# A change to a kernel

A Trainium2 kernel in raw Bass. Each change is traced through the code before it is run; then its result is given, and at the end why.

## The inputs

From the reference program:

~~~python
D_MODEL = 1024
BATCH = 1
SEQ = 256
DEPTH = 2
GRID_W = 64
CTX_LEN = 256
HEAD_DIM = 64
ATTN_WIDTH = D_MODEL // 2
N_Q_HEADS = ATTN_WIDTH // HEAD_DIM
N_KV_HEADS = 2
Q_GROUP = N_Q_HEADS // N_KV_HEADS
KV_WIDTH = N_KV_HEADS * HEAD_DIM
ATTN_SCALE = HEAD_DIM ** -0.5
Q_BLOCK = 128
ROPE_THETA = 10000.0
POOL_WINDOWS = (2, 4, 8, 16)
POOL_WIDTH = D_MODEL - ATTN_WIDTH
POOL_GROUP_DIM = POOL_WIDTH // len(POOL_WINDOWS)
IN_A_WIDTH = ATTN_WIDTH + 2 * KV_WIDTH + POOL_WIDTH
OUT_A_WIDTH = ATTN_WIDTH + POOL_WIDTH
CHUNK = 128
GMLP_WIDTH = D_MODEL
GMLP_GROUPS = 8
GMLP_GROUP_DIM = GMLP_WIDTH // GMLP_GROUPS
D_FF = 2816
N_MOD = 9
EPS = 1e-6
N_EVEN = (DEPTH + 1) // 2
N_ODD = DEPTH // 2
CHUNK_2 = 64
ROPE_BASE = 10000.0
RET_HEADS = 4
RET_DIM = 128
RET_VDIM = 128
ATT_HEADS = 8
ATT_DIM = 64
ATT_LEFT_CHUNKS = 8
REL_CLIP = 128
REL_SIZE = CHUNK_2 - 1 + REL_CLIP + 1
SB_HEADS = 16
SB_DIM = 64
SB_BLOCK = 128
N_EXPERTS = 16
N_GROUPS = 4
TOP_K = 2
D_EXPERT = 512
def setup_inputs(seed=0):
    out = dict(first_inputs(seed))
    for name, value in second_inputs(seed + 1).items():
        if name != "x":
            out[name + "_2"] = value
    return out
def setup_inputs(seed=0):
    import zlib
    import numpy as np
    out = dict(_drawn_inputs(seed))
    spreads = {}
    factors = {'qk_norm_g': 5.309,
     'norm1_g_2': 4.371,
     'att_q_norm_g_2': 5.34,
     'att_k_norm_g_2': 7.848,
     'att_rel_bias_2': 3.883}
    for name, (base, spread) in spreads.items():
        noise = np.random.default_rng([zlib.crc32(name.encode()), seed]).standard_normal(out[name].shape)
        drawn = base * np.exp(spread * noise) if base else spread * noise
        out[name] = __import__('jax').numpy.asarray(drawn.astype(out[name].dtype))
    for name, factor in factors.items():
        out[name] = (out[name] * factor).astype(out[name].dtype)
    return out
~~~

## The kernel

This version passes the check below. Parts that the changes do not touch are left out, as marked.

~~~python
from contextlib import ExitStack
import numpy as np
import concourse.bass as bass
from concourse import mybir
ALU = mybir.AluOpType
ACT = mybir.ActivationFunctionType
AX = mybir.AxisListType
F32 = mybir.dt.float32
F32R = mybir.dt.float32r
P = 128
D = 1024
KT = D // P
S = 256
TT = S // P
FF = 2816
FT = FF // P
GRID_W = 64
THETA = 10000.0
# ... lines 19 to 25 left out
UW = KT * 2 * P
CAP = 96
# ... lines 28 to 34 left out
SLOTS = 4
BANK = 512
SIGMOID, SQRT, EXP_LN, GELU, SILU = 2, 3, 6, 11, 18
# ... lines 38 to 48 left out
FFN_UNITS = [("up", i) for i in range(4)]
# ... lines 50 to 53 left out
Y_BANK = ((4, 0), (4, 1), (5, 0), (5, 1), (6, 0), (6, 1), (7, 0), (2, 0))
# ... lines 55 to 87 left out
)
UNIT0 = {}
_u = 0
# ... lines 91 to 96 stand in the diff
O_FIRST = {"q": 0, "k": 4, "v": 8}
O_SCORES = (4, 6, 8, 10, 14, 15, 18, 19)
O_SUMS = tuple(n + 3 for n in O_SCORES)
O_OUT = (10, 12, 20, 21, 22, 23, 24, 25)
O_STEPS = 27
LIN0 = {"a_in": 0, "a_out": 5, "c_in": 9, "c_out": 17, "e_in": 21, "e_out": 35, "o_in": 39, "o_out": 51}
HEAD0 = {"a": 0, "e": 3, "r": 7}
ROT0 = {"a": 0, "e": 3}
HEAD_NORMS = {"a": (3, 4), "e": (4, 4), "r": (2, 0)}
ROT_BANK_A = (2, 3, 0)
LIN_TILE0 = {"a_in": 0, "c_in": 6, "e_in": 14, "o_in": 28}
UPDATES = {"load": 0, "down0": 16, "a_out": 24, "down1": 32, "down2": 40, "c_out": 48, "down3": 56, "e_out": 64,
           "moe0": 72, "o_out": 80, "moe1": 88}
SPLIT0, _u = {}, 0
# ... lines 111 to 113 left out
    SPLIT0[_name] = _u
# ... lines 115 to 130 left out
TAB, _c = {}, 0
for _name, _n in _TABS:
    TAB[_name] = slice(_c, _c + _n)
    _c += _n
NTABS = _c
NORMS = ((2 * S, 0, 0, 1, 0, "load"), (2 * S, 0, 3, 4, 1, "down0"), (S, 0, 6, 7, 2, "a_out"),
# ... lines 137 to 173 left out
    inv = THETA ** (-np.arange(0, 32, 2) / 32.0)
# ... lines 175 to 177 left out
    inv = THETA ** (-np.arange(0, P, 2) / float(P))
# ... lines 179 to 189 left out
    decay = np.stack([np.where(seen, g ** d, 0.0) * P ** -0.5 for g in gamma])
# ... lines 191 to 194 left out
    before = np.concatenate([strict, np.ones((P, P)), strict], 1)
# ... lines 196 to 203 left out
    def wait(self):
        self.eng.wait_ge(self.sem, self.n)
# ... lines 206 to 219 left out
def wait(eng, sem, value):
    if not isinstance(value, int) or value > 0:
        eng.wait_ge(sem, value)
def row(ap, i):
    return ap[:, bass.ds(i, 1), :].rearrange("p a n -> p (a n)")
def program(nc, x_in, cols_in, tabs_in, pool_w_in, w_sp_in, b_sp_in, router_in, router_b_in, rel_in,
            mod_w, mod_dual, mod_rows, up_w, down_w, lin_w, moe_w, ext_dram, out):
    with ExitStack() as ctx:
# ... lines 228 to 231 left out
        def rounded(name, at, shape):
            return nc.alloc_sbuf_tensor_at(name, shape, F32R, offset=at)
        ring_at = -(-nc.sbuf_base // 32) * 32
        ring = sb("ring", [P, SLOTS, FT * P])
# ... lines 236 to 245 left out
        SG_at = -(-nc.sbuf_base // 32) * 32
        SG = sb("SG", [P, 4, BANK])
        CAT_at = -(-nc.sbuf_base // 32) * 32
        CAT = sb("CAT", [P, KT, S])
        CB_at = -(-nc.sbuf_base // 32) * 32
        CB = sb("CB", [P, NE, S])
        cols = sb("cols", [P, NCOLS])
        tabs_at = -(-nc.sbuf_base // 32) * 32
# ... lines 254 to 256 left out
        w_sp = sb("w_sp", [P, 8, P])
        b_sp_at = -(-nc.sbuf_base // 32) * 32
        b_sp = sb("b_sp", [P, 8, P])
# ... lines 260 to 267 left out
        roots = sb("roots", [P, 2, 2 * S])
# ... lines 269 to 271 left out
        small = sb("small", [P, 64])
        eps = sb("eps", [P, 1])
        work = sb("work", [P, 24, 32])
        combT = rs[0:NE, 0:S]
        PS = ctx.enter_context(nc.psum_tensor("PS", [P, 8, BANK], F32))
        full = [sem(f"weights_full{s}") for s in range(SLOTS)]
        moe_full = [sem(f"moe_full{s}") for s in range(MOE_SLOTS)]
        unit_done = sem("unit_done")
# ... lines 280 to 284 left out
        ld_first, ld_rest, ld_ext, bias_masked = sem("ld_first"), sem("ld_rest"), sem("ld_ext"), sem("bias_masked")
# ... lines 286 to 294 left out
        lin_ready = sem("lin_ready")
        hsq_ready, hms_psum, hn_ready = (
            sem(n) for n in ("hsq_ready", "hms_psum", "hn_ready"))
        rot_psum, rot_ready = sem("rot_psum"), sem("rot_ready")
        pool_psum, pool_ready, poolw_psum = sem("pool_psum"), sem("pool_ready"), sem("poolw_psum")
        at_biased = sem("at_biased")
        at_scores, at_max, at_exp, at_probs, at_tpsum, at_tready, at_out, at_kept = (
            sem(n) for n in ("at_scores", "at_max", "at_exp", "at_probs", "at_tpsum", "at_tready",
                             "at_out", "at_kept"))
        cat_ready = sem("cat_ready")
        v_sums, v_ready, sv_psum = sem("v_sums"), sem("v_ready"), sem("sv_psum")
        v_squared, v_summed = sem("v_squared"), sem("v_summed")
        re_scores, re_decayed, re_out, re_kept = (
# ... lines 308 to 313 left out
        w_high, w_low = sem("w_high"), sem("w_low")
# ... lines 315 to 323 left out
        hr_ready = sem("hr_ready")
# ... lines 325 to 327 left out
        def tab(name):
            return tabs[:, TAB[name]]
        def col(name):
            return cols[:, COL[name]]
# ... lines 332 to 334 left out
        def landed(u):
            return 16 * ((u - (6 * NE if u >= UNIT0["o_in"] else 0)) // SLOTS + 1)
# ... lines 337 to 352 left out
        IN_HIGH = [rounded(f"IN_HIGH{i}", G_at + (7168 + UW * i) * 4, [P, UW])[:, :] for i in range(2)]
        def by_tile(ap):
            return ap.rearrange("p (k c) -> p k c", k=KT)
# ... lines 356 to 361 stand in the diff
            v = g_flat[:, at:at + n]
            if len(shape) == 1:
                return v
            if len(shape) == 2:
                return v.rearrange("p (a b) -> p a b", a=shape[0])
            return v.rearrange("p (a b c) -> p a b c", a=shape[0], b=shape[1])
        A_QK, A_SQ, A_R = scratch(0, 1536), scratch(1536, 1536), scratch(3072, 1536)
        A_V, A_P, A_POOLED = scratch(4608, 4, P), scratch(5120, TT, 512), scratch(6144, 4, S)
        PROBS, PT = scratch(7168, 6, 512), scratch(10240, 2, 512)
        C_U, C_V, C_T = scratch(0, 8, S), scratch(2048, TT, D), scratch(4096, 8, S)
# ... lines 372 to 379 stand in the diff
        def at_width(which, t):
            return 4 * P if which == "a" else (t + 1) * P
        def at_col(what, s, n=1):
            first = {"top": 40, "neg": 46, "sum": 52, "inv": 58}[what] + s % 6
            return small[:, first:first + n]
# ... lines 385 to 419 left out
        at = 2 * KT * WIDE
# ... lines 421 to 432 left out
        PLACE_W = small[:, 26:28]
# ... lines 434 to 464 left out
        def _(sp):
            def load(u, g, turns, count, width, src):
                if isinstance(count, int) and UNIT0["o_in"] <= count - 1 < UNIT0["o_in"] + SLOTS:
                    count = UNIT0["moe0"] + SLOTS + 1 + O_IN_TAKES[u % SLOTS]
                wait(sp, unit_done, count - SLOTS)
                dst = ring[:, u % SLOTS, 0:width]
                if len(src.shape) == 3:
                    dst = dst.rearrange("p (d n) -> p d n", d=src.shape[1])
                sp.dma_start(dst, src).then_inc(full[u % SLOTS], 16)
            def source(w, i):
                return w[bass.ds(i, 1)].rearrange("a p n -> p (a n)")
            def stream(name, n, w, first, width=UW, peel=0):
                u0 = UNIT0[name]
                repeat(sp, n, SLOTS, lambda g, s, i: load(u0 + s, g, 1, i + (u0 + 1), width,
                                                          source(w, i + first)), peel)
# ... lines 480 to 493 left out
            def ffn(f):
                lead, first = 2, UNIT0["ffn%d" % f if f else "up0"]
                def unit(i):
# ... lines 497 to 503 left out
                    kind, at = FFN_UNITS[i]
# ... lines 505 to 515 left out
            def moe(l):
                u0 = UNIT0[f"moe{l}"]
                for p, (e, i) in enumerate(MOE_ORDER):
                    free = u0 + p - MOE_SLOTS + 1 if p >= MOE_SLOTS else u0 - SLOTS + MOE_TAKES[moe_slot(l, p)] + 1
                    sp.wait_ge(unit_done, free)
                    sp.dma_start(moe_ring[:, moe_slot(l, p), :], moe_w[6 * (NE * l + e) + i])\
                        .then_inc(moe_full[moe_slot(l, p)], 16)
            def rest_pass(l):
# ... lines 524 to 526 left out
                with sp.If(sp.value_load(over[0:1, 0:1], min_val=0, max_val=1) > 0):
                    sp.wait_ge(unit_done, u0 + NE * 6)
                    def body(g, s, i):
                        wait(sp, sems["unit"], i - 3)
                        sp.dma_start(ring[:, s, 0:UW], source(moe_w, i + NE * 6 * l)).then_inc(sems[f"full{s}"], 16)
                    repeat(sp, NE * 6, SLOTS, body, peel=1)
                    sp.wait_ge(sems["unit"], NE * 6)
# ... lines 534 to 536 left out
            stream("a_out", 4, lin_w, LIN0["a_out"])
            ffn(1)
            ffn(2)
# ... lines 540 to 546 stand in the diff
            for i, (kind, c) in enumerate(O_UNITS):
                load(UNIT0["o_in"] + i, 0, 0, UNIT0["o_in"] + i + 1, UW, source(lin_w, LIN0["o_in"] + O_FIRST[kind] + c))
            stream("o_out", 4, lin_w, LIN0["o_out"])
# ... lines 550 to 557 left out
        def _(pe):
            mm, tr = pe.matmul, pe.transpose
            def arrived(u, g=0, turns=0):
                pe.wait_ge(full[u % SLOTS], g * (16 * turns) + landed(u))
            def mod_unit(i):
# ... lines 563 to 566 left out
                last.then_inc(unit_done, 1)
# ... lines 568 to 612 left out
            def mean_square(n, d):
                pe.wait_ge(sq_ready, KT * n + d + 1)
                N = NORMS[n][0]
# ... lines 616 to 752 left out
            def lead_products(name, n, bank=0):
                pairs = in_pairs(name, 0, in_high(name, 0))
                for k in range(KT):
                    (h_split if name in SPLIT0 else h_arrived)(n, k)
                    for c in range(2):
                        for j, (w, h) in enumerate(pairs):
                            last = mm(PS[:, bank, c * S:(c + 1) * S], w[:, k, c * P:(c + 1) * P], h[:, k, :],
                                      start=(k + c + j == 0), stop=(k == KT - 1 and j == len(pairs) - 1),
                                      skip_group_check=True)
                return last
            def in_products(name, i, s, dst, weights_move, at):
                pairs = in_pairs(name, i, in_high(name, i))
                for k in range(KT):
                    for j, (w, h) in enumerate(pairs):
                        a, b = (h[:, k, at], w[:, k, :]) if weights_move else (w[:, k, at], h[:, k, :])
                        last = mm(dst, a, b, start=(k + j == 0), stop=(k + j == KT + len(pairs) - 2))
                return last
# ... lines 770 to 787 left out
            def by_tokens(name, n, unit, tile):
                t0 = LIN_TILE0[name] + tile
                def body(g, s, i):
                    in_arrived(name, unit, g, s, i)
                    wait(pe, lin_ready, i + (t0 - 3))
                    for t in range(TT):
                        last = in_products(name, unit + i, s, PS[:, (tile + s) % 4, t * S:(t + 1) * S], True,
                                           slice(t * P, (t + 1) * P))
                    last.then_inc(unit_done, 1)
                repeat(pe, n, SLOTS, body)
# ... lines 798 to 820 left out
            def head_norm(which, sq, mean, chunks=None):
                n, bank = HEAD_NORMS[which]
                for c in chunks or range(n):
                    pe.wait_ge(hsq_ready, HEAD0[which] + c + 1)
                    mm(PS[:, bank + c, :], tab(mean), sq[:, c * BANK:(c + 1) * BANK], start=True, stop=True)\
                        .then_inc(hms_psum, 1)
            def rotation(src, width, rot):
                for c in range(0, width, BANK):
                    n = min(BANK, width - c)
                    mm(PS[:, c // BANK, 0:n], tab(rot), src[:, c:c + n], start=True, stop=True)\
                        .then_inc(rot_psum, 1)
            def attention(which, behind_two=None):
                first = 0 if which == "a" else 16
                for r in range(11):
# ... lines 835 to 865 left out
                    if r >= 3:
# ... lines 867 to 872 left out
                        for k in range(keys):
                            for half in range(2):
# ... lines 875 to 878 left out
                                last = mm(PS[64 * half:64 * half + 64, 6 + i % 2, t * P:(t + 1) * P], v,
                                          PT[:, half, k * P:(k + 1) * P], start=(k == 0), stop=(k == keys - 1),
                                          skip_group_check=True)
                        last.then_inc(at_out, 2)
            def mixer_a():
# ... lines 884 to 894 left out
                def turn_pairs(c):
                    at = slice(c * BANK, min((c + 1) * BANK, 5 * S))
                    pe.wait_ge(hn_ready, c + 1)
                    mm(PS[:, ROT_BANK_A[c], 0:at.stop - at.start], tab("rot_axial"), A_QK[:, at], start=True, stop=True)\
                        .then_inc(rot_psum, 1)
# ... lines 900 to 912 left out
                pe.wait_ge(lin_ready, 6)
# ... lines 914 to 921 left out
                pe.wait_ge(rot_ready, 3)
# ... lines 923 to 929 left out
                pe.wait_ge(at_kept, 4)
                out_proj("a_out", 2)
            def mixer_c():
                by_features("c_in", 4, 0, 0, 4)
                by_tokens("c_in", 4, 4, 4)
                for g in range(8):
                    if g % 4 == 0:
                        pe.wait_ge(v_ready, g // 2 + 2)
                    for t in range(TT):
                        last = mm(PS[:, 4 + g // 2, (g % 2) * S + t * P:(g % 2) * S + (t + 1) * P],
                                  C_V[:, t, g * P:(g + 1) * P], w_sp[:, g, :], start=True, stop=True)
                    if g % 2:
# ... lines 942 to 985 stand in the diff
                        pe.wait_ge(sb_z, p)
                    for cut, keys, queries in ((slice(0, S), slice(0, P), slice(0, S)), (slice(S, S + P), slice(P, S), slice(P, S))):
                        for half in range(2):
# ... lines 989 to 1001 left out
                def pair_out(p):
                    pe.wait_ge(lin_ready, t0 + O_AT["v", p // 2] + 1)
# ... lines 1004 to 1007 left out
                    for t, cut, keys in ((0, slice(0, S), slice(0, S)), (1, slice(P, S), slice(S, S + P))):
                        for half in range(2):
                            at = 128 * p + 64 * half
                            last = mm(PS[64 * half:64 * half + 64, 4 + p % 2, cut], O_V[:, t, at:at + 64], a[:, half, keys],
                                      start=(t == 0), stop=(t == 1), skip_group_check=True)
# ... lines 1013 to 1019 stand in the diff
                        pair_sums(O_SUMS.index(n))
                    if n in O_SCORES:
# ... lines 1022 to 1216 left out
                            last.then_inc(sems["unit"], 1)
# ... lines 1218 to 1227 left out
                            last.then_inc(sems["unit"], 1)
# ... lines 1229 to 1246 left out
        def _(act):
            line = Line(act, act_line)
            af = act.activation
            def load_table(number):
                act.add_instruction(mybir.InstLoadActFuncSet(name=nc.get_next_instruction_name(), ins=[], outs=[],
                                                             act_func_set_id=number))
# ... lines 1253 to 1316 left out
            def split_in(name, i):
                u = UNIT0[name] + i
                act.wait_ge(full[u % SLOTS], landed(u))
                early = i < 2 and name != "o_in"
                act.wait_ge(unit_done, u - 3 if early else max(UNIT0[name], u - 1))
                af(in_high(name, i), by_tile(ring[:, u % SLOTS, 0:UW]), ACT.Copy).then_inc(w_high, 1)
# ... lines 1323 to 1408 left out
            def attention(which):
                first = 0 if which == "a" else 16
                cat0 = 0 if which == "a" else 4
                for r in range(11):
                    if r < 8:
                        W = at_width(which, r % 2)
                        for s in (2 * r, 2 * r + 1):
# ... lines 1416 to 1419 left out
                            af(PROBS[:, s % 6, 0:W], src, ACT.Exp, scale=(0.125 if which == "a" else 1.0),
                               bias=at_col("neg", s), accum_out=at_col("sum", s)).then_inc(at_exp, 1)
                    if 2 <= r <= 9:
                        q = r - 2
                        W = at_width(which, q % 2)
# ... lines 1425 to 1433 left out
            def mixer_a():
                def square(c):
                    w = slice(c * BANK, (c + 1) * BANK)
                    act.wait_ge(lin_ready, c + 1)
                    af(A_SQ[:, w], A_QK[:, w], ACT.Square).then_inc(hsq_ready, 1)
# ... lines 1439 to 1449 left out
                for c in range(2):
                    af(A_POOLED[:, 2 * c:2 * c + 2, :], PS[:, 4 + c, :].rearrange("p (g n) -> p g n", g=2),
                       ACT.Copy).then_inc(pool_ready, 1)
                attention("a")
                out_parts(2, at_kept, 4, cat_ready, 1)
            def mixer_c():
                for t in range(4):
                    evacuate("c_in", t, t, C_U[:, 2 * t:2 * t + 2, :], func=ACT.Gelu_apprx_tanh)
                for t in range(4):
                    cut = slice(t * S, (t + 1) * S)
                    evacuate("c_in", 4 + t, 4 + t, C_V[:, :, cut], func=ACT.Gelu_apprx_tanh)
                    act.wait_ge(lin_ready, LIN_TILE0["c_in"] + 5 + t)
                    for i in range(TT):
                        last = af(C_SQ[:, i, cut], C_V[:, i, cut], ACT.Square, accum_out=small[:, 4 * i + t:4 * i + t + 1])
                    last.then_inc(v_squared, 1)
                act.wait_ge(v_summed, 1)
# ... lines 1466 to 1488 stand in the diff
                    kind, c = O_UNITS[i]
                    act.wait_ge(unit_done, UNIT0["o_in"] + i + 1)
                    src = PS[:, 6 + i % 2, :].rearrange("p (t n) -> p t n", t=2)
# ... lines 1492 to 1496 left out
                    last.then_inc(lin_ready, 1)
                def split_o(i):
                    u = UNIT0["o_in"] + i
                    act.wait_ge(full[u % SLOTS], landed(u))
                    act.wait_ge(unit_done, max(UNIT0["o_in"], u - 2))
                    af(in_high("o_in", i), by_tile(ring[:, u % SLOTS, 0:UW]), ACT.Copy).then_inc(w_high, 1)
                def softplus(p):
# ... lines 1504 to 1508 left out
                    line.wait()
                    line(af(e, e, ACT.Exp, scale=-1.0))
                    line.wait()
                    af(e, e, ACT.Ln, bias=1.0).then_inc(sb_log, 1)
                def weights(p):
                    a = o_work("z", p)
                    act.wait_ge(sb_w, p + 1)
                    af(a, a, ACT.Exp).then_inc(sb_a, 1)
                def kept(p):
                    act.wait_ge(sb_out, p + 1)
                    af(CAT[:, p, :], PS[:, 4 + p % 2, 0:S], ACT.Copy).then_inc(sb_kept, 1)
# ... lines 1520 to 1559 left out
                def outputs(e):
                    act.wait_ge(mo_tready, e0 + e + 1)
                    for n in range(2):
                        if e == NE - 1 and n == 0:
                            act.wait_ge(y_half, l + 1)
                        else:
                            act.wait_ge(unit_done, u0 + MOE_AT[e, 5] + 1)
                        af(YGH[0:CAP, n * BANK:(n + 1) * BANK], PS[0:CAP, n, :], ACT.Copy,
                           scale=PLACE_W[0:CAP, e % 2:e % 2 + 1]).then_inc(mo_yhigh, 1)
# ... lines 1569 to 1574 left out
                def turned(e):
                    act.wait_ge(mo_gtpsum, e0 + e + 1)
                    af(GXH[:, :], PS[:, 0, 0:ET * CAP], ACT.Copy).then_inc(mo_gthigh, 1)
# ... lines 1578 to 1624 left out
                            act.wait_ge(sems["unit"], e * 6 + (f + 1))
# ... lines 1626 to 1681 left out
        def _(dve):
# ... lines 1683 to 1759 left out
            def split_in(name, units):
                for i in units:
                    u = UNIT0[name] + i
                    dve.wait_ge(w_high, SPLIT0[name] + i + 1)
                    tt(by_tile(ring_low[:, u % SLOTS, 0:UW]), by_tile(ring[:, u % SLOTS, 0:UW]), in_high(name, i),
                       ALU.subtract).then_inc(w_low, 1)
# ... lines 1766 to 1852 left out
            def gate_columns(f):
                N = NORMS[FFNS[f][0]][0]
# ... lines 1855 to 1934 left out
            def attention(which, behind_two=None):
# ... lines 1936 to 1938 left out
                for r in range(9):
                    if which == "a" and r == 2:
                        behind_two()
                    if r < 8:
                        W = at_width(which, r % 2)
                        for s in (2 * r, 2 * r + 1):
                            dve.wait_ge(at_scores, first + s + 1)
                            if which == "e":
                                if s >= 6:
                                    dve.wait_ge(at_tpsum, first + s - 5)
                                c0 = P if r % 2 == 0 else 0
# ... lines 1950 to 1953 left out
                                line(dve.tensor_reduce(at_col("top", s), PS[:, s % 4, 0:W], AX.X, ALU.max))
# ... lines 1955 to 1959 left out
                    if r >= 1:
                        q = r - 1
                        W = at_width(which, q % 2)
# ... lines 1963 to 1968 left out
            def mixer_a():
# ... lines 1970 to 1973 left out
                def pooled():
# ... lines 1975 to 1978 left out
                    last.then_inc(cat_ready, 1)
                attention("a", pooled)
                add_out("a_out", 0, 5, 2)
            def mixer_c():
# ... lines 1983 to 1988 left out
                line.wait()
                for half in range(2):
                    for t in range(TT):
                        v = C_V[:, t, half * BANK:(half + 1) * BANK]
                        ts(v, v, small[:, 20 + t:21 + t], None, ALU.mult).then_inc(v_ready, 1)
                def gated(g):
                    dve.wait_ge(dve_line, line.n - (1 if g < 7 else 0))
                    last = dve.tensor_tensor(CAT[:, g, :], C_T[:, g, :], C_U[:, g, :], ALU.mult)
                    if g == 7:
                        last.then_inc(cat_ready, 1)
                for g in range(8):
# ... lines 2000 to 2004 left out
                             in1=b_sp[:, g, :].unsqueeze(1).to_broadcast([P, TT, P]), op0=ALU.mult, op1=ALU.add))
                    if g:
                        gated(g - 1)
# ... lines 2008 to 2030 stand in the diff
                    dve.wait_ge(sb_scores, p + 1)
                    if p >= 6:
# ... lines 2033 to 2035 left out
                def logs(p):
                    z, l = o_work("z", p), o_work("l", p)
                    dve.wait_ge(sb_log, p + 1)
                    stt(out=l, in0=z, scalar=0.0, in1=l, op0=ALU.max, op1=ALU.add).then_inc(sb_l, 1)
# ... lines 2040 to 2141 left out
                def outputs(e):
                    for n in range(2):
                        dve.wait_ge(mo_yhigh, 2 * (e0 + e) + n + 1)
                        w = slice(n * BANK, (n + 1) * BANK)
                        stt(out=YGL[0:CAP, w], in0=PS[0:CAP, n, :], scalar=PLACE_W[0:CAP, e % 2:e % 2 + 1],
                            in1=YGH[0:CAP, w], op0=ALU.mult, op1=ALU.subtract).then_inc(mo_y, 1)
                def gated(e, f):
                    dve.wait_ge(mo_silu, 4 * (e0 + e) + f + 1)
                    w = slice(f * P, (f + 1) * P)
                    if f == 0 and e0 + e:
                        dve.wait_ge(mo_gtpsum, e0 + e)
                    tt(GT[0:CAP, w], GATE[0:CAP, w], PS[0:CAP, 2 + f % 2, P:2 * P], ALU.mult)\
                        .then_inc(mo_g, 1)
                def turned(e):
                    dve.wait_ge(mo_gthigh, e0 + e + 1)
                    tt(GXL[:, :], PS[:, 0, 0:ET * CAP], GXH[:, :], ALU.subtract).then_inc(mo_gtready, 1)
# ... lines 2158 to 2208 left out
                            wait(dve, sems["unit"], e * 6 - 6)
# ... lines 2210 to 2240 left out
    both = np.stack([gate, up], 1).reshape(KT, P, 2, m // P, P)
# ... lines 2242 to 2297 left out
~~~

## The check

Each version is built for the chip and then run in the instruction-level simulator with its race detector on. The run must end, and the outputs must be finite and agree with the reference within bounds. A version can fail by a data race, a semaphore race, a deadlock, NaN or inf, wrong values, a read of memory that it has not written, or a refusal by the build. The simulator fills memory that was never written with NaN and refuses most reads of bytes that still belong to an earlier tile.

## Change 1, to the kernel above

~~~diff
--- before.py
+++ after.py
@@ -91,6 +91,21 @@
 for _name, _n in UNITS:
     UNIT0[_name] = _u
     _u += _n
+E_UNITS = (("aq", 0), ("ak", 0), ("aq", 1), ("ak", 1), ("av", 0), ("av", 1), ("rq", 0), ("rk", 0), ("rq", 1), ("rk", 1),
+           ("rv", 0), ("rv", 1), ("rg", 0), ("rg", 1))
+E_AT = {unit: i for i, unit in enumerate(E_UNITS)}
+E_FIRST = {"rq": 0, "rk": 2, "aq": 4, "ak": 6, "rg": 8, "rv": 10, "av": 12}
+E_COLS = {"rq": 0, "rk": 1024, "aq": 2048, "ak": 3072}
+E_BUFFER = {2: 0, 3: 1, 4: 2, 5: 0, 6: 1, 7: 2, 8: 0, 9: 1, 10: 0, 11: 1, 12: 0, 13: 1}
+E_BEFORE = {5: 2, 6: 3, 7: 4, 8: 5, 9: 6, 10: 8, 11: 9, 12: 10, 13: 11}
+E_SPLIT_AT = {2 * (i - 2) if i < 10 else 2 * (i - 1): i for i in E_BUFFER}
+E_SCORES = (7, 9, 10, 12, 13, 15, 16, 18)
+E_TURNS = tuple(n + 2 for n in E_SCORES)
+E_OUT = tuple(n + 4 for n in E_SCORES)
+E_MEANS, E_ROTATIONS = (2, 4, 6, 8), (14, 16, 18, 20)
+E_RET_SCORES, E_RET_OUT, E_RET_MEANS = (18, 20, 22, 22), (22, 24), (23, 25)
+E_RET_BANK, E_RET_OUT_BANK = (5, 5, 0, 1), (5, 2)
+E_STEPS = 28
 O_UNITS = (("q", 0), ("k", 0), ("q", 1), ("k", 1), ("v", 0), ("q", 2), ("k", 2), ("q", 3), ("k", 3), ("v", 1),
            ("v", 2), ("v", 3))
 O_AT = {unit: i for i, unit in enumerate(O_UNITS)}
@@ -356,6 +371,8 @@
         def in_high(name, i):
             if name == "o_in":
                 return by_tile(O_HIGH[i % 3])
+            if name == "e_in" and i >= 2:
+                return by_tile(E_HIGH[E_BUFFER[i]])
             return by_tile(FFN_HIGH[2 + i] if i < 2 else IN_HIGH[(i + 1) % 2])
         def scratch(at, *shape):
             n = int(np.prod(shape))
@@ -372,8 +389,16 @@
         C_SQ = CAT[:, :, :].rearrange("p a b -> p (a b)").rearrange("p (t n) -> p t n", t=TT)
         E_QK, E_G = scratch(0, 4096), scratch(4096, 1024)
         E_V = scratch(5120, TT, 1024)
-        E_T, E_R = scratch(7168, 2048), scratch(9216, 2048)
+        E_T = scratch(9728, 1024)
+        E_PROBS, E_PT = scratch(7168, 6, S), scratch(8704, 4, S)
+        w_sp_flat, b_sp_flat = (ap[:, :, :].rearrange("p a b -> p (a b)") for ap in (w_sp, b_sp))
+        E_SQ = [roots[:, i, :] for i in range(2)]
+        E_WIDE = (b_sp_flat[:, BANK:2 * BANK], w_sp_flat[:, BANK:2 * BANK])
+        E_ROT_T, E_ROT_R = w_sp_flat[:, 0:BANK], b_sp_flat[:, 0:BANK]
         BIAS = CB[:, 0:8, :]
+        E_HIGH = (rounded("E_HIGH0", CB_at + 8 * S * 4, [P, UW])[:, :],
+                  rounded("E_HIGH1", tabs_at + TAB["pool"].start * 4, [P, UW])[:, :],
+                  rounded("E_HIGH2", SG_at, [P, UW])[:, :])
         CAT_LOW = by_tile(FFN_HIGH[3])
         OUT_HIGH = [h_parts[:, 4 * i:4 * i + 4, :].rearrange("p a b -> p (a b)").rearrange("p (k c) -> p k c", k=KT)
                     for i in range(2)]
@@ -540,7 +565,8 @@
             stream("c_in", 8, lin_w, LIN0["c_in"])
             stream("c_out", 4, lin_w, LIN0["c_out"])
             ffn(3)
-            stream("e_in", 14, lin_w, LIN0["e_in"])
+            for i, (kind, c) in enumerate(E_UNITS):
+                load(UNIT0["e_in"] + i, 0, 0, UNIT0["e_in"] + i + 1, UW, source(lin_w, LIN0["e_in"] + E_FIRST[kind] + c))
             stream("e_out", 4, lin_w, LIN0["e_out"])
             moe(0)
             rest_pass(0)
@@ -942,44 +968,120 @@
                         last.then_inc(sv_psum, 1)
                 pe.wait_ge(cat_ready, 2)
                 out_proj("c_out", 5)
+            def half_unit(name, units, after, i, c):
+                bank = 6 + i % 2
+                if c == 0:
+                    pe.wait_ge(w_low, SPLIT0[name] + i + 1)
+                    if i >= 2:
+                        pe.wait_ge(lin_ready, LIN_TILE0[name] + i - 1)
+                if i == 0:
+                    last = lead_products(name, after, bank) if c == 0 else None
+                else:
+                    last = in_products(name, i, 0, PS[:, bank, c * S:(c + 1) * S], units[i][0].endswith("v"),
+                                       slice(c * P, (c + 1) * P))
+                if last is not None and (c or i == 0):
+                    last.then_inc(unit_done, 1)
             def mixer_e():
-                by_features("e_in", 10, 0, 0, 6)
-                by_tokens("e_in", 4, 10, 10)
-                pe.wait_ge(lin_ready, LIN_TILE0["e_in"] + 14)
-                rotation(E_QK, 2048, "rot_half")
-                pe.wait_ge(rot_ready, 7)
-                head_norm("e", E_T, "mean64")
-                for h in range(4):
+                t0 = LIN_TILE0["e_in"]
+                halves = (slice(0, 64), slice(64, 128))
+                def scores(r):
+                    i, t = r // 2, r % 2
+                    W, q0, k0 = at_width("e", t), 2048 + i * S + t * P, 3072 + i * S
+                    pe.wait_ge(hn_ready, HEAD0["e"] + 2 * (i // 2) + 2)
+                    for half in range(2):
+                        if r:
+                            pe.wait_ge(at_biased, 2 * r - 1 + half)
+                        mm(PS[:, half, 0:W], E_QK[halves[half], q0:q0 + P], E_QK[halves[half], k0:k0 + W], start=True,
+                           stop=True).then_inc(at_scores, 1)
+                def turns(r):
+                    for half in range(2):
+                        s = 2 * r + half
+                        pe.wait_ge(at_probs, 16 + s + 1)
+                        if r and half == 0:
+                            pe.wait_ge(at_tready, 16 + 2 * r)
+                        for k in range(r % 2 + 1):
+                            last = mm(PS[:, 2, half * S + k * P:half * S + (k + 1) * P], E_PROBS[:, s % 6, k * P:(k + 1) * P],
+                                      tab("flip"), start=True, stop=True)
+                        last.then_inc(at_tpsum, 1)
+                def outputs(r):
+                    i, t = r // 2, r % 2
+                    pe.wait_ge(lin_ready, t0 + E_AT["av", i // 2] + 1)
+                    pe.wait_ge(at_tready, 16 + 2 * r + 2)
+                    if t == 0 and i:
+                        pe.wait_ge(at_kept, 4 + i)
+                    for k in range(t + 1):
+                        for half in range(2):
+                            at = 512 + (2 * i + half) * 64
+                            last = mm(PS[halves[half], 3, t * P:(t + 1) * P], E_V[:, k, at:at + 64],
+                                      E_PT[:, 2 * (r % 2) + half, k * P:(k + 1) * P], start=(k == 0), stop=(k == t),
+                                      skip_group_check=True)
+                    last.then_inc(at_out, 2)
+                def mean_squares(c):
+                    pe.wait_ge(hsq_ready, HEAD0["e"] + c + 1)
+                    if c:
+                        pe.wait_ge(hr_ready, HEAD0["e"] + c)
+                    mm(PS[:, 4, :], tab("mean64"), E_SQ[c % 2], start=True, stop=True).then_inc(hms_psum, 1)
+                def turn_pairs(c):
+                    kind, h = E_UNITS[6 + c]
+                    at = E_COLS[kind] + h * BANK
+                    pe.wait_ge(lin_ready, t0 + 6 + c + 1)
+                    if c == 0:
+                        pe.wait_ge(hr_ready, HEAD0["e"] + 4)
+                    else:
+                        pe.wait_ge(rot_ready, ROT0["e"] + c)
+                    mm(PS[:, 4, :], tab("rot_half"), E_QK[:, at:at + BANK], start=True, stop=True).then_inc(rot_psum, 1)
+                def retention_scores(h):
+                    pe.wait_ge(rot_ready, ROT0["e"] + 2 * (h // 2) + 2)
+                    if h == 1:
+                        pe.wait_ge(re_decayed, 1)
+                    if h == 2:
+                        pe.wait_ge(at_biased, 16)
                     for t in range(TT):
-                        last = mm(PS[:, h, t * S:(t + 1) * S], E_QK[:, 1024 + h * S + t * P:1024 + h * S + (t + 1) * P],
-                                  E_QK[:, h * S:(h + 1) * S], start=True, stop=True)
+                        last = mm(PS[:, E_RET_BANK[h], t * S:(t + 1) * S],
+                                  E_QK[:, 1024 + h * S + t * P:1024 + h * S + (t + 1) * P], E_QK[:, h * S:(h + 1) * S],
+                                  start=True, stop=True)
                     last.then_inc(re_scores, 1)
-                for h in range(4):
-                    pe.wait_ge(re_decayed, h + 1)
-                    for t in range(TT):
-                        last = mm(PS[:, 4 + h // 2, (h % 2) * S:(h % 2 + 1) * S], E_V[:, t, h * P:(h + 1) * P],
-                                  SG[:, h, t * S:(t + 1) * S], start=(t == 0), stop=(t == TT - 1))
-                    last.then_inc(re_out, 1)
-                head_norm("r", E_T[:, 1024:2048], "mean128")
+                def retention_out(c):
+                    pe.wait_ge(lin_ready, t0 + E_AT["rv", c] + 1)
+                    if c:
+                        pe.wait_ge(at_tready, 32)
+                    for h in (2 * c, 2 * c + 1):
+                        pe.wait_ge(re_decayed, h + 1)
+                        for t in range(TT):
+                            last = mm(PS[:, E_RET_OUT_BANK[c], (h % 2) * S:(h % 2 + 1) * S], E_V[:, t, h * P:(h + 1) * P],
+                                      SG[:, h, t * S:(t + 1) * S], start=(t == 0), stop=(t == TT - 1))
+                        last.then_inc(re_out, 1)
+                def retention_means(c):
+                    pe.wait_ge(hsq_ready, HEAD0["r"] + c + 1)
+                    if c:
+                        pe.wait_ge(hr_ready, HEAD0["r"] + 1)
+                    else:
+                        pe.wait_ge(rot_ready, ROT0["e"] + 4)
+                    mm(PS[:, 4, :], tab("mean128"), E_SQ[c], start=True, stop=True).then_inc(hms_psum, 1)
+                for n in range(E_STEPS):
+                    half_unit("e_in", E_UNITS, 6, n // 2, n % 2)
+                    if n in E_OUT:
+                        outputs(E_OUT.index(n))
+                    if n in E_TURNS:
+                        turns(E_TURNS.index(n))
+                    if n in E_MEANS:
+                        mean_squares(E_MEANS.index(n))
+                    if n in E_ROTATIONS:
+                        turn_pairs(E_ROTATIONS.index(n))
+                    if n in E_RET_OUT:
+                        retention_out(E_RET_OUT.index(n))
+                    if n in E_RET_MEANS:
+                        retention_means(E_RET_MEANS.index(n))
+                    for h in range(4):
+                        if n == E_RET_SCORES[h]:
+                            retention_scores(h)
+                    if n in E_SCORES:
+                        scores(E_SCORES.index(n))
                 pe.wait_ge(cat_ready, 4)
-                attention("e")
                 pe.wait_ge(at_kept, 8)
                 out_proj("e_out", 7)
             def mixer_o():
                 t0 = LIN_TILE0["o_in"]
-                def half_unit(i, c):
-                    bank = 6 + i % 2
-                    if c == 0:
-                        pe.wait_ge(w_low, SPLIT0["o_in"] + i + 1)
-                        if i >= 2:
-                            pe.wait_ge(lin_ready, t0 + i - 1)
-                    if i == 0:
-                        last = lead_products("o_in", 8, bank) if c == 0 else None
-                    else:
-                        moves = O_UNITS[i][0] == "v"
-                        last = in_products("o_in", i, 0, PS[:, bank, c * S:(c + 1) * S], moves, slice(c * P, (c + 1) * P))
-                    if last is not None and (c or i == 0):
-                        last.then_inc(unit_done, 1)
                 def pair_scores(p):
                     pe.wait_ge(lin_ready, t0 + O_AT["k", p // 2] + 1)
                     if p:
@@ -1013,7 +1115,7 @@
                     last.then_inc(sb_out, 1)
                 for n in range(O_STEPS):
                     if n < 24:
-                        half_unit(n // 2, n % 2)
+                        half_unit("o_in", O_UNITS, 8, n // 2, n % 2)
                     if n in O_OUT:
                         pair_out(O_OUT.index(n))
                     if n in O_SUMS:
@@ -1466,23 +1568,91 @@
                 af(small[:, 18:20], small[:, 16:18], ACT.Sqrt, scale=1.0 / D, bias=eps[:, 0:1]).then_inc(v_sums, 1)
                 out_parts(5, cat_ready, 2)
             def mixer_e():
-                for t in range(8):
-                    evacuate("e_in", t, t, E_QK[:, t * BANK:(t + 1) * BANK], reverse=t in (4, 5))
-                for t in (8, 9):
-                    evacuate("e_in", t, t, E_G[:, (t - 8) * BANK:(t - 7) * BANK], func=ACT.Silu)
-                for t in range(10, 14):
-                    evacuate("e_in", t, t, E_V[:, :, (t - 10) * S:(t - 9) * S])
-                act.wait_ge(lin_ready, LIN_TILE0["e_in"] + 14)
-                act.wait_ge(rot_ready, 7)
-                head_norm("e", E_QK[:, 2048:4096], E_T, E_R)
-                act.wait_ge(hn_ready, HEAD0["e"] + 4)
-                for c in range(2):
+                def evacuate_e(i):
+                    kind, c = E_UNITS[i]
+                    act.wait_ge(unit_done, UNIT0["e_in"] + i + 1)
+                    src = PS[:, 6 + i % 2, :]
+                    if kind == "rg":
+                        last = af(E_G[:, c * BANK:(c + 1) * BANK], src, ACT.Silu)
+                    elif kind in E_COLS:
+                        dst = E_QK[:, E_COLS[kind] + c * BANK:E_COLS[kind] + (c + 1) * BANK]
+                        if kind == "aq":
+                            dst, src = (ap.rearrange("p (b n) -> p b n", n=P) for ap in (dst, src))
+                            src = src[:, :, ::-1]
+                        last = af(dst, src, ACT.Copy)
+                    else:
+                        at = (512 if kind == "av" else 0) + c * S
+                        last = af(E_V[:, :, at:at + S], src.rearrange("p (t n) -> p t n", t=TT), ACT.Copy)
+                    last.then_inc(lin_ready, 1)
+                def split_e(i):
+                    u = UNIT0["e_in"] + i
+                    act.wait_ge(full[u % SLOTS], landed(u))
+                    act.wait_ge(unit_done, UNIT0["e_in"] + (E_BEFORE[i] + 1 if i in E_BEFORE else 0))
+                    af(in_high("e_in", i), by_tile(ring[:, u % SLOTS, 0:UW]), ACT.Copy).then_inc(w_high, 1)
+                def squares_of(c):
+                    kind, h = E_UNITS[c]
+                    at = E_COLS[kind] + h * BANK
+                    act.wait_ge(lin_ready, LIN_TILE0["e_in"] + c + 1)
+                    if c >= 2:
+                        act.wait_ge(hms_psum, HEAD0["e"] + c - 1)
+                    af(E_SQ[c % 2], E_QK[:, at:at + BANK], ACT.Square).then_inc(hsq_ready, 1)
+                def roots_of(which, c):
+                    act.wait_ge(hms_psum, HEAD0[which] + c + 1)
+                    if which == "r":
+                        act.wait_ge(hn_ready, HEAD0["e"] + 4)
+                    elif c >= 2:
+                        act.wait_ge(hn_ready, HEAD0["e"] + c - 1)
+                    w = E_WIDE[c % 2]
+                    line(af(w, PS[:, 4, :], ACT.Ln, bias=eps[:, 0:1]))
+                    line.wait()
+                    af(w, w, ACT.Exp, scale=-0.5).then_inc(hr_ready, 1)
+                def probabilities(r):
+                    W = at_width("e", r % 2)
+                    for s in (2 * r, 2 * r + 1):
+                        act.wait_ge(at_max, 8 + r + 1)
+                        p = E_PROBS[:, s % 6, 0:W]
+                        af(p, p, ACT.Exp, bias=at_col("neg", s), accum_out=at_col("sum", s)).then_inc(at_exp, 1)
+                def turned(r):
+                    W = at_width("e", r % 2)
+                    for half in range(2):
+                        act.wait_ge(at_tpsum, 16 + 2 * r + half + 1)
+                        if r >= 2:
+                            act.wait_ge(at_out, 16 + 2 * r - 2)
+                        af(E_PT[:, 2 * (r % 2) + half, 0:W], PS[:, 2, half * S:half * S + W], ACT.Copy).then_inc(at_tready, 1)
+                def kept(i):
+                    act.wait_ge(at_out, 16 + 4 * i + 4)
+                    af(CAT[:, 4 + i, :], PS[:, 3, 0:S], ACT.Copy).then_inc(at_kept, 1)
+                def retained(c):
                     act.wait_ge(re_out, 2 * c + 2)
-                    af(E_T[:, c * BANK:(c + 1) * BANK], PS[:, 4 + c, :], ACT.Copy).then_inc(re_kept, 1)
-                act.wait_ge(re_kept, 2)
-                head_norm("r", E_T[:, 0:1024], E_T[:, 1024:2048], E_R)
-                act.wait_ge(cat_ready, 4)
-                attention("e")
+                    t = E_T[:, c * BANK:(c + 1) * BANK]
+                    af(t, PS[:, E_RET_OUT_BANK[c], :], ACT.Copy).then_inc(re_kept, 1)
+                    act.wait_ge(re_kept, c + 1)
+                    act.wait_ge(hms_psum, HEAD0["e"] + 4)
+                    af(E_SQ[c], t, ACT.Square).then_inc(hsq_ready, 1)
+                load_table(EXP_LN)
+                for n in range(E_STEPS):
+                    if n % 2 == 0 and 2 <= n <= 24:
+                        evacuate_e(n // 2 - 1)
+                    if n in E_MEANS:
+                        squares_of(E_MEANS.index(n))
+                    for i in range(4):
+                        if n == E_OUT[2 * i + 1] + 1:
+                            kept(i)
+                    if n - 1 in E_TURNS:
+                        turned(E_TURNS.index(n - 1))
+                    if n - 1 in E_SCORES:
+                        probabilities(E_SCORES.index(n - 1))
+                    if n - 1 in E_MEANS:
+                        roots_of("e", E_MEANS.index(n - 1))
+                    if n - 1 in E_RET_OUT:
+                        retained(E_RET_OUT.index(n - 1))
+                    if n - 1 in E_RET_MEANS:
+                        roots_of("r", E_RET_MEANS.index(n - 1))
+                    if n in E_SPLIT_AT:
+                        split_e(E_SPLIT_AT[n])
+                load_table(SILU)
+                evacuate_e(12)
+                evacuate_e(13)
                 out_parts(7, at_kept, 8, cat_ready, 4)
             def mixer_o():
                 def evacuate_o(i):
@@ -2008,23 +2178,80 @@
                 gated(7)
                 add_out("c_out", 72, 5, 5)
             def mixer_e():
-                line(ts(small[:, 24:25], col("aq_gain"), 0.125, None, ALU.mult))
-                split_in("e_in", range(2, 14))
-                dve.wait_ge(lin_ready, LIN_TILE0["e_in"] + 14)
-                rotation("e", E_QK, 2048, E_T, E_R, "cos_half", "sin_half")
-                head_norm("e", E_QK[:, 2048:4096], E_R, (small[:, 24:25],) * 2 + (col("ak_gain"),) * 2)
-                for h in range(4):
+                def biased(r):
+                    i, t = r // 2, r % 2
+                    W, c0 = at_width("e", t), P if t == 0 else 0
+                    for s in (2 * r, 2 * r + 1):
+                        dve.wait_ge(at_scores, 16 + s + 1)
+                        if s >= 6:
+                            dve.wait_ge(at_tpsum, 16 + s - 5)
+                        dve.tensor_tensor_reduce(
+                            E_PROBS[:, s % 6, 0:W], PS[:, s % 2, 0:W], BIAS[:, 2 * i + s % 2, c0:c0 + W], 1.0, -3.0e38, ALU.add,
+                            ALU.max, at_col("top", s)).then_inc(at_biased, 1)
+                    dve.wait_ge(at_biased, 2 * r + 2)
+                    ts(at_col("neg", 2 * r, 2), at_col("top", 2 * r, 2), -1.0, None, ALU.mult).then_inc(at_max, 1)
+                def scaled(r):
+                    W = at_width("e", r % 2)
+                    dve.wait_ge(at_exp, 16 + 2 * r + 2)
+                    line(dve.reciprocal(at_col("inv", 2 * r, 2), at_col("sum", 2 * r, 2)))
+                    line.wait()
+                    for s in (2 * r, 2 * r + 1):
+                        p = E_PROBS[:, s % 6, 0:W]
+                        ts(p, p, at_col("inv", s), None, ALU.mult).then_inc(at_probs, 1)
+                def normed(c):
+                    kind, h = E_UNITS[c]
+                    at = E_COLS[kind] + h * BANK
+                    t = E_QK[:, at:at + BANK]
+                    dve.wait_ge(hr_ready, HEAD0["e"] + c + 1)
+                    stt(out=t, in0=t, scalar=small[:, 24:25] if kind == "aq" else col("ak_gain"), in1=E_WIDE[c % 2],
+                        op0=ALU.mult, op1=ALU.mult).then_inc(hn_ready, 1)
+                def rotated(c):
+                    kind, h = E_UNITS[6 + c]
+                    at = E_COLS[kind] + h * BANK
+                    src = E_QK[:, at:at + BANK]
+                    tiles = lambda ap: ap.rearrange("p (a n) -> p a n", n=S)
+                    wide = lambda name: tab(name).unsqueeze(1).to_broadcast([P, TT, S])
+                    dve.wait_ge(lin_ready, LIN_TILE0["e_in"] + 6 + c + 1)
+                    line(tt(tiles(E_ROT_T), tiles(src), wide("cos_half"), ALU.mult))
+                    dve.wait_ge(rot_psum, ROT0["e"] + c + 1)
+                    line(tt(tiles(E_ROT_R), tiles(PS[:, 4, :]), wide("sin_half"), ALU.mult))
+                    line.wait()
+                    tt(src, E_ROT_T, E_ROT_R, ALU.add).then_inc(rot_ready, 1)
+                def decayed(h):
                     dve.wait_ge(re_scores, h + 1)
-                    tt(SG[:, h, :], PS[:, h, :], tab("decay")[:, h * BANK:(h + 1) * BANK], ALU.mult)\
+                    tt(SG[:, h, :], PS[:, E_RET_BANK[h], :], tab("decay")[:, h * BANK:(h + 1) * BANK], ALU.mult)\
                         .then_inc(re_decayed, 1)
-                head_norm("r", E_T[:, 0:1024], E_R, (None, None))
-                dve.wait_ge(hn_ready, HEAD0["r"] + 2)
-                for c in range(2):
+                def retained(c):
+                    t = E_T[:, c * BANK:(c + 1) * BANK]
+                    dve.wait_ge(hr_ready, HEAD0["r"] + c + 1)
+                    tt(t, t, E_WIDE[c], ALU.mult).then_inc(hn_ready, 1)
+                def gated(c):
                     w = slice(c * BANK, (c + 1) * BANK)
+                    dve.wait_ge(hn_ready, HEAD0["r"] + c + 1)
+                    dve.wait_ge(lin_ready, LIN_TILE0["e_in"] + E_AT["rg", c] + 1)
                     tt(CAT[:, 2 * c:2 * c + 2, :].rearrange("p a n -> p (a n)"), E_T[:, w], E_G[:, w], ALU.mult)\
                         .then_inc(cat_ready, 1)
-                dve.wait_ge(cat_ready, 4)
-                attention("e")
+                line(ts(small[:, 24:25], col("aq_gain"), 0.125, None, ALU.mult))
+                line.wait()
+                dve.wait_ge(bias_masked, 1)
+                for n in range(E_STEPS + 1):
+                    if n - 2 in E_SCORES:
+                        scaled(E_SCORES.index(n - 2))
+                    if n - 2 in E_MEANS:
+                        normed(E_MEANS.index(n - 2))
+                    if n - 1 in E_SCORES:
+                        biased(E_SCORES.index(n - 1))
+                    if n - 1 in E_ROTATIONS:
+                        rotated(E_ROTATIONS.index(n - 1))
+                    for h in range(4):
+                        if n - 1 == E_RET_SCORES[h]:
+                            decayed(h)
+                    if n - 2 in E_RET_MEANS:
+                        retained(E_RET_MEANS.index(n - 2))
+                    if n in E_SPLIT_AT:
+                        split_in("e_in", (E_SPLIT_AT[n],))
+                gated(0)
+                gated(1)
                 add_out("e_out", 144, 2, 7)
             def mixer_o():
                 def masked(p):
~~~

### Trace

1. Hunks, in diff order.
 - Constants: `E_UNITS` (14 units), E_HIGH buffer tables, and step tables for 28 steps.
 - `in_high`: units 2 to 13 move to `E_HIGH`.
 - Buffers: `E_T`, `E_PROBS`, `E_PT` in G; `E_SQ` in `roots`; `E_WIDE`, `E_ROT_T`, `E_ROT_R` in `w_sp`/`b_sp`; `E_HIGH` in CB, tabs and SG.
 - SP: loads follow `E_UNITS`.
 - PE: `half_unit` shared (banks 6, 7). Attention uses banks 0 to 3, means and rotations 4, retention 5, 0, 1 and then 5, 2.
 - ACT and DVE: matching step loops, with two table loads on ACT.

2. Does the reordering fetch the right weights? The old order put rq at 0, rk 2, aq 4, ak 6, rg 8, rv 10, av 12. `E_FIRST` holds the same numbers. av goes to `512 + c*S`, and `outputs` reads `512 + (2*i+half)*64`. The v units take tokens from `slice(c*P, (c+1)*P)` into half c of the bank. This agrees.

3. Can a high buffer be overwritten early? Buffer 0 serves units 2, 5, 8, 10, 12; buffer 1 serves 3, 6, 9, 11, 13; buffer 2 serves 4, 7. `E_BEFORE` gives 5:2, 8:5, 10:8, 12:10, and 7:4. `split_e(5)` waits for `UNIT0["e_in"] + 3`, so unit 2 is done. `split_e(13)` waits for unit 11. Low slots follow the ring: unit u lands only after u-4 is done. Closed.

4. Sizes of the aliases: UW is 8*2*128 = 2048 floats. SG is 4*512 = 2048, and CB planes 8 to 15 are 8*256 = 2048, disjoint from `BIAS`. The extent of the pool table is left out. `E_PROBS` ends at 8704, `E_PT` at 9728, `E_T` at 10752, so they are disjoint. Unit 7 in SG is multiplied in PE steps 14 and 15; `decayed(0)` writes SG after `re_scores` 1 from step 18. The Trainium skill's TensorE page has matmuls complete in program order, so that is ordered.

5. `E_SQ` over `roots`: `squares_of(0)` needs lin_ready of unit 0, which follows `lead_products`, which needs every tile of h. `E_SQ[0]` is rewritten by `squares_of(2)` after `hms_psum` +1. `E_WIDE[0]` is rewritten by `roots_of("e", 2)` after `hn_ready` +1. Both close.

6. Banks 6 and 7: unit i waits `lin_ready` t0+i-1, meaning unit i-2 is evacuated. For unit 2 this is t0+1, for 7 t0+6, for 13 t0+12. Unit 0 increments at c=0 only and the others at c=1. Closed.

7. Banks 0 and 1: scores(r) half waits `at_biased` 2r-1+half. For r=1 half 0 this is 1, the reader of bank 0 for s=0. For r=7 half 1 it is 14, the reader for s=13. Retention scores 2 and 3 wait for `at_biased` 16 before taking banks 0 and 1. Closed.

8. Bank 2, transposes. `turns(r)` issues half 0 into columns 0:W and increments `at_tpsum` to 16+2r+1; half 1 then waits only for `at_probs` 16+2r+2 and writes columns 256 onward. `turned(r)` half 0 waits `at_tpsum` 16+2r+1 and reads `PS[:, 2, 0:W]`. Is the read kept away from the half 1 write? At r=0, ACT step 10 first runs `evacuate_e(4)`, which needs unit 4; that unit finished in PE step 9 before `turns(0)` was issued. `at_tready` is consulted only at half 0 with r above 0. Nothing holds PE half 1 back from ACT half 0. The bytes differ but bank and quadrants are the same, and the Trainium skill's PSUM page says such a pair of engines raises PSUM_COLLISION even at disjoint columns. This pair is unordered for every r.

9. Bank 3: `outputs` signals once after both halves, `kept(i)` waits 16+4i+4, and the next pair waits `at_kept` 4+i. For i=1, `kept(0)` is at ACT step 14 and `outputs(2)` at PE step 14. It closes.

10. Bank 4: means wait for `hr_ready`, the first rotation waits HEAD0+4, and rotation c waits for `rot_ready` c. `retention_means(0)` waits for rotation 4, the second for HEAD0["r"]+1. Clean.

11. Bank 5. `retention_scores(0)` at step 18 and (1) at step 20 both write all 512 columns; the second waits `re_decayed` 1. `decayed(1)` on DVE, at n=21, reads `PS[:, E_RET_BANK[1], :]`, bank 5, and then makes `re_decayed` 2. `retention_out(0)` at PE step 22 has `E_RET_OUT_BANK[0]` = 5. Its loop starts at h=0 with `pe.wait_ge(re_decayed, 1)`, already met, and writes `PS[:, 5, 0:256]`. The wait for 2 comes only at h=1, after those two matmuls.

12. Does another wait at PE steps 20 to 22 imply `decayed(1)`?
 - `w_low` for unit 11 comes from DVE n=20.
 - `lin_ready` t0+10 and the rv0 wait t0+11 come from ACT, whose step 21 needs `at_probs` 32 from `scaled(7)`, DVE n=20.
 - `outputs(7)` needs `at_tready` 32, by the same chain.
 - The wait for `rot_ready` +4 is in `retention_scores(2)`, issued after `retention_out(0)` in step 22; `rotated(3)` also precedes `decayed(1)`.
 None covers it. PE may overwrite head 1 scores in columns 0:256 while DVE reads them. This is an overlap of the very bytes.

13. Bank 2 for `retention_out(1)`: it waits `at_tready` 32, the last turned copy. That is enough.

14. Could a deadlock come first? `scores(0)` in step 7 needs `normed(1)`, DVE n=6, fed by ACT n=5. `turn_pairs(3)` in step 20 needs unit 9, evacuated at ACT 20 after PE 19. `outputs(6)` in step 20 needs `kept(2)`, ACT 20, fed by PE 19. `retention_out(0)` needs unit 10, finished at PE 21. `split_e(13)` at ACT 24 needs unit 11, done at PE 23, and is used at 26. No cycle appears.

15. ACT tables: EXP_LN is loaded before Ln and Exp, SILU before units 12 and 13. What the later norm loads is left out. The `E_PROBS` slots s%6 are reused only after `at_tpsum` 16+s-5, the transpose of s-6. `biased` takes one PSUM input and one SBUF input, which is legal.

16. Two faults remain, both unordered accesses. The bank 2 collision is met first, from step 9. The bank 5 overwrite at step 22 needs only byte overlap to be reported. Semaphores and progress otherwise balance, so the forecast is a data race.

Verdict before the run: it fails with a data race (chance of passing: 8 in 100).

### Result

The version failed with a data race.

~~~text
PsumBankConflict: PSUM bank conflict (core 0): Activation READ(PS) and the earlier PE WRITE(PS) both use PSUM bank 2, partitions 0-31, and nothing orders them: the earlier instruction is PE instruction #7819 and engine Activation is only synchronized with PE instructions through #7818.
Prior Instruction I-10484 :  PE Matmult wait:S[at_probs]>=18 out=[dt.float32@PS_set+1280:[[4096, 128], [1, 128]]] in=[dt.float32@tabs_set+128:[[7824, 128], [1, 128]], dt.float32@G_set+7424:[[11264, 128], [1, 128]]] start_tensor_calc=True stop_tensor_calc=True tile_size=(128, 128) tile_position=(0, 0)  update:S[at_tpsum]++1
Current Instruction I-20192 : ACT Activation wait:S[at_tpsum]>=17 out=[dt.float32@G_set+8704:[[11264, 128], [1, 128]]] in=[dt.float32@PS_set+1024:[[4096, 128], [1, 128]], 0, 1, 0] func=ActivationFunctionType.Copy  update:S[at_tready]++1
~~~

## Trying a fix

Step 8 found it. I-10484 is `turns(0)`, half 1: `at_probs` 18, `PS` offset 1280, bank 2 column 256. I-20192 is `turned(0)`, half 0: `at_tpsum` 17, offset 1024. Its wait must count both halves. Step 11's bank 5 overwrite needs `re_decayed` 2 before head 0.

~~~diff
--- before.py
+++ after.py
@@ -1047,5 +1047,5 @@
                         pe.wait_ge(at_tready, 32)
                     for h in (2 * c, 2 * c + 1):
-                        pe.wait_ge(re_decayed, h + 1)
+                        pe.wait_ge(re_decayed, 2 * c + 2)
                         for t in range(TT):
                             last = mm(PS[:, E_RET_OUT_BANK[c], (h % 2) * S:(h % 2 + 1) * S], E_V[:, t, h * P:(h + 1) * P],
@@ -1616,5 +1616,5 @@
                     W = at_width("e", r % 2)
                     for half in range(2):
-                        act.wait_ge(at_tpsum, 16 + 2 * r + half + 1)
+                        act.wait_ge(at_tpsum, 16 + 2 * r + 2)
                         if r >= 2:
                             act.wait_ge(at_out, 16 + 2 * r - 2)
~~~

`turned(r)` now starts after both transposes, and `turns(r+1)` already waits for both copies. `retention_out(0)` starts after `decayed(1)`, which DVE issues at n=21 and which needs nothing from PE step 22; `retention_out(1)` waits for `re_decayed` 4, issued at n=23. Counts stay the same and no cycle appears. The remaining risk is a hidden fault in the left-out parts, such as the extent of the pool table or the later activation tables. Chance of passing: 82 in 100.

The patched version passed the check.

The run confirms that the patched version passes, with both waits in place; it was not run on a chip. The wait in `turned(r)` cures the bank 2 fault. It gives up the overlap of the half 0 copy with half 1's transposes. The bank 5 wait gives up starting head 0's products while `decayed(1)` reads. The same line also holds head 2's products until `decayed(3)` is done, which no fault here asks for: those products go to bank 2, and `decayed(3)` reads bank 1. No run tested either hunk alone, and none showed the bank 5 fault.

## Why change 1 failed

The deciding rule is in the message: two engines that use one PSUM bank and the same partitions need an order between them, even where no bytes overlap. The Trainium skill's PSUM page measures a PE write against a ScalarE read on one bank and quadrant as PSUM_COLLISION, even at disjoint columns, with mostly wrong data read. A chip would be harmed whenever the two accesses coincide (not run).

The second fault needs only the ordinary rule for bytes: a writer waits for every reader of what it overwrites. Before the change, the retention products went to banks 4 and 5 and the scores to banks 0 to 3, so no product could overwrite scores. What ordered the transposes in the old `attention` is in left-out lines.

The trace in hindsight. The forecast was right. Step 8 decided it: it named bank 2, the half 0 read and the half 1 write. The result confirms the r = 0 pair; the other seven r follow from the code only.

Steps 11 and 12 named a second fault, bank 5. No run shows it in the failing version, but the code supports it. The patched version does not have it, since head 0 and head 1 both wait for `re_decayed` 2.

Left-out lines: the extent of the pool table in step 4 and the later norm's table in step 15. Neither carried the verdict.

To carry over. When a change puts two halves of one handoff into one PSUM bank with an increment per half, check that each write by one engine and each read by the other on the same bank and the same 32-partition quadrants are ordered, one way or the other, even where the columns differ. Here either the copy of half 0 waits for half 1's transposes, or those transposes wait for the copy. A writer that reuses bytes must be ordered after every reader of the old contents.
